# A change to a kernel

A Trainium2 kernel in Tile. Each change is traced through the code before it is run; then its result is given, and at the end why.

## The inputs

From the reference program:

~~~python
D_MODEL = 1024
BATCH = 1
SEQ = 256
DEPTH = 1
D_MIX = D_MODEL
MLSTM_HEADS = 4
MLSTM_DQK = D_MODEL // 16
MLSTM_DV = D_MODEL // 8
GDN_HEADS = 4
GDN_DK = D_MODEL // 8
GDN_DV = D_MODEL // 8
CONV_K = 4
CHUNK = 64
GATE_SOFTCAP = 15.0
ML_QK = MLSTM_HEADS * MLSTM_DQK
ML_V = MLSTM_HEADS * MLSTM_DV
GD_QK = GDN_HEADS * GDN_DK
GD_V = GDN_HEADS * GDN_DV
SPLIT_SIZES = (ML_QK, ML_QK, ML_V, ML_V, MLSTM_HEADS, MLSTM_HEADS,
               GD_QK, GD_QK, GD_V, GD_V, GDN_HEADS, GDN_HEADS)
SPLIT_OFFSETS = tuple(int(o) for o in np.cumsum(SPLIT_SIZES)[:-1])
D_IN_PROJ = int(sum(SPLIT_SIZES))
N_MEM = 256
XA_HEADS = 4
XA_DH = D_MODEL // XA_HEADS
N_EXPERTS = 32
TOP_K = 4
D_EXPERT = D_MODEL
SWIGLU_LIMIT = 7.0
SWIGLU_ALPHA = 1.702
MOE_BLOCK = 256
DEEPNORM_ALPHA = (2.0 * DEPTH) ** 0.25
DEEPNORM_BETA = (8.0 * DEPTH) ** -0.25
LN_EPS = 1e-5
NORM_EPS = 1e-6
kernel_name = 'hybrid_mlstm_gdn_memxattn_moe_deepnorm'
~~~

The reference program's inputs, by name, type and shape:

~~~text
x: float32 [1, 256, 1024]
mem: float32 [1, 256, 1024]
w_in: float32 [1, 1024, 3600]
mlstm_b_i: float32 [1, 4]
mlstm_b_f: float32 [1, 4]
mlstm_norm_w: float32 [1, 512]
gdn_conv_w: float32 [1, 4, 1536]
gdn_a_log: float32 [1, 4]
gdn_dt_bias: float32 [1, 4]
gdn_norm_w: float32 [1, 128]
w_out: float32 [1, 1024, 1024]
ln1_g: float32 [1, 1024]
ln1_b: float32 [1, 1024]
xa_wq: float32 [1, 1024, 1024]
xa_wk: float32 [1, 1024, 1024]
xa_wv: float32 [1, 1024, 1024]
xa_wo: float32 [1, 1024, 1024]
ln2_g: float32 [1, 1024]
ln2_b: float32 [1, 1024]
router_w: float32 [1, 1024, 32]
router_b: float32 [1, 32]
exp_w_gu: float32 [1, 32, 1024, 2048]
exp_b_gu: float32 [1, 32, 2048]
exp_w_down: float32 [1, 32, 1024, 1024]
exp_b_down: float32 [1, 32, 1024]
ln3_g: float32 [1, 1024]
ln3_b: float32 [1, 1024]
~~~

## The kernel

This version passes the check below. Parts that the changes do not touch are left out, as marked.

~~~python
import math
from contextlib import ExitStack
import concourse.bass as bass
import concourse.tile as tile
from concourse import mybir
from concourse.masks import make_identity
from concourse._compat import with_exitstack
F32 = mybir.dt.float32
F32R = mybir.dt.float32r
BF16 = mybir.dt.bfloat16
I32 = mybir.dt.int32
U32 = mybir.dt.uint32
# ... lines 13 to 15 left out
P = 128
D = 1024
KT = 8
T = 256
NH = 4
NE = 32
SLOTS = 64
ALPHA = 2.0 ** 0.25
LN_EPS = 1e-5
NORM_EPS = 1e-6
BIG = 1.0e30
OFF = 10000.0
# ... lines 28 to 34 stand in the diff
EARLY = 3
SLOTS2 = ("mth", "mtl", "kTh", "kTl", "vmh", "vml")
class Lanes:
    def __init__(self):
        self.now, self.lanes = 0.0, []
    def add(self, gen, delay=0.0):
        self.lanes.append([self.now + delay, gen])
    def run(self, main):
        blocked = None
        while True:
            lane = next((l for l in self.lanes if l[0] <= self.now), None)
            if lane is not None:
                self.step(lane)
            elif blocked is None or blocked():
# ... lines 49 to 57 left out
            else:
                self.now = min(l[0] for l in self.lanes)
    def step(self, lane):
        try:
            busy, later = next(lane[1])
            self.now += busy
            lane[0] = self.now + later
        except StopIteration:
            self.lanes.remove(lane)
    def drain(self):
        while self.lanes:
            lane = min(self.lanes, key=lambda l: l[0])
            self.now = max(self.now, lane[0])
            self.step(lane)
# ... lines 72 to 77 left out
class InOrder:
    def __init__(self, tc, eng):
        self.tc, self.eng = tc, eng
    def __getattr__(self, n):
        f = getattr(self.eng, n)
        return lambda *a, **k: self.tc.keep_in_program_order(f(*a, **k))
@with_exitstack
def kernel_body(
    ctx: ExitStack,
    tc: tile.TileContext,
    x, x_t, mem_t, w_in, small, mlstm_norm_w, gdn_norm_w, w_out, ln1_g, ln1_b, xa_wq, xa_wk, xa_wv, xa_wo, ln2_g, ln2_b, ln2_c,
# ... lines 89 to 92 left out
    slots=SLOTS,
):
# ... lines 95 to 98 left out
    psp = ctx.enter_context(tc.tile_pool(name="psp", bufs=1, space=bass.MemoryType.PSUM))
    def psum(name):
        return psp.tile([P, 512], F32, tag="tr", name=name, bufs=2)
# ... lines 102 to 106 left out
    rings = [ctx.enter_context(tc.tile_pool(name="ring0", bufs=RINGS[0], side="left"))]
    taken2 = []
    def chunk(name, r=0):
        if r == 2:
            taken2.append(name)
            return at([P, 2048], SLOTS2[(len(taken2) - 1) % 6], name=name)
        return rings[r].tile([P, 2048], F32, tag=f"w{r}", name=name)
    com = ctx.enter_context(tc.tile_pool(name="com", bufs=1, side="left"))
    cw_s = ExitStack()
    cw = cw_s.enter_context(tc.tile_pool(name="cw", bufs=1, side="left"))
    mix_s = ExitStack()
    mix = mix_s.enter_context(tc.tile_pool(name="mix", bufs=1, side="right"))
    def ct(shape, tag, dtype=F32, name=None, bufs=None):
        return com.tile(shape, dtype, tag=tag, name=name or tag, bufs=bufs)
    def wt(shape, tag, dtype=F32, name=None, bufs=None):
        return cw.tile(shape, dtype, tag=tag, name=name or tag, bufs=bufs)
    def ft(shape, tag, dtype=F32, name=None, bufs=None):
        return mix.tile(shape, dtype, tag=tag, name=name or tag, bufs=bufs)
    pin = tc.keep_in_program_order
    lanes = Lanes()
    x2d = ct([P, 2, D], "x")
    x_sb = [x2d[:, c, :] for c in range(2)]
    xs = (ct([P, KT, T], "xth", F32R), ct([P, KT, T], "xtl", F32R))
    xt_in = chunk("xt_in").rearrange("p (k t) -> p k t", k=KT)
# ... lines 131 to 135 left out
    nc.scalar.activation(junk0, junk0, AF.Tanh)
    pin(nc.scalar.dma_start(sml, small))
# ... lines 138 to 141 left out
    mixed2 = wt([P, 2, D], "mixed")
    msl = wt([P, KT, T], "otl", F32R, "msl")
    gph, gpl = (wt([P, 2, KT, 4, 32], "whl", F32R, n, bufs=3)[:, 0] for n in ("gph", "gpl"))
    nc.gpsimd.memset(gph.bitcast(F32), 0.0)
    nc.gpsimd.memset(gpl.bitcast(F32), 0.0)
# ... lines 147 to 227 stand in the diff
        return psp.tile([P, 512], F32, tag="sv", name=name, bufs=4)
    def transpose_split(src, c, xs, bank=psum, qs=(0, 1), later=0.0):
        for q in qs:
            ps = bank("ps_tr")
            pv = ps.rearrange("p (k t) -> p k t", k=4)
            for i in range(4):
                k = q * 4 + i
                nc.tensor.transpose(pv[:, i, :], src[:, k * P:k * P + P], ident)
            nc.scalar.activation(xs[0][:, q * 4:q * 4 + 4, c * P:c * P + P], pv, AF.Copy)
            nc.vector.tensor_sub(xs[1][:, q * 4:q * 4 + 4, c * P:c * P + P], pv,
                                 xs[0][:, q * 4:q * 4 + 4, c * P:c * P + P])
# ... lines 239 to 253 left out
    def v4(a):
        return a.rearrange("p (h s) -> p h s", h=NH)
    def bc2(m):
        return m.unsqueeze(1).to_broadcast([P, 2, P])
    def bc4(m):
        return m.unsqueeze(1).to_broadcast([P, NH, P])
    done = set()
    def wait(*flags):
        while not all(f in done for f in flags):
            yield 0.0, 0.4
# ... lines 264 to 271 left out
    for lv in range(7):
# ... lines 273 to 275 left out
        masks.append(m)
# ... lines 277 to 304 left out
    warm = sv("ps_warm")
    for _ in range(WARM):
        nc.tensor.matmul(warm[:, 0:P], ident, ident, start=True, stop=True)
    for q in range(4):
        qs = slice(2 * q, 2 * q + 2)
        pin(nc.scalar.activation(xs[0][:, qs, :], xt_in[:, qs, :], AF.Copy))
        pin(nc.vector.tensor_sub(xs[1][:, qs, :], xt_in[:, qs, :], xs[0][:, qs, :]))
        if q == 0:
            pin(nc.scalar.activation(gph[:, :, :, 0:4], gst, AF.Copy))
            pin(nc.vector.tensor_sub(gpl[:, :, :, 0:4], gst, gph[:, :, :, 0:4]))
    def gates():
# ... lines 316 to 347 left out
        for c in range(2):
            cs = slice(c * P, c * P + P)
# ... lines 350 to 361 left out
        for c in range(2):
            cs = slice(c * P, c * P + P)
# ... lines 364 to 376 left out
    k0 = ft([P, NH, P], "k0")
# ... lines 378 to 384 left out
    rq = ft([P, 2, NH], "rq")
# ... lines 386 to 392 left out
        nc.scalar.activation(y, ps, AF.Copy, scale=convw[:, 3, blk:blk + 1])
# ... lines 394 to 398 left out
    def post_k(hp):
        def lane(ps):
            for j in range(2):
                h = hp * 2 + j
                conv_silu(ps[:, j * T:j * T + T], 4 + h, kT[h])
                yield 0.0, 1.2
            done.add(f"k{hp}")
            yield from wait("gates")
            pt = psum("ps_t")
            for j in range(2):
                nc.tensor.transpose(pt[:, j * P:j * P + P], kT[hp * 2 + j][:, 0:P], ident)
            yield 0.43, 0.2
            for j in range(2):
                h = hp * 2 + j
                nc.scalar.activation(k0[:, h, :], pt[:, j * P:j * P + P], AF.Copy, scale=kend[:, h:h + 1])
        return lane
    def post_v(hp):
        def lane(ps):
            ys = []
            for j in range(2):
                h = hp * 2 + j
                y = ft([P, T], ("r_t", "r_e")[j], name="vy")
                conv_silu(ps[:, j * T:j * T + T], 8 + h, y)
                ys.append(y)
                yield 0.0, 1.2
            yield from wait("rk")
            pt = psum("ps_t")
            ptv = pt.rearrange("p (j c f) -> p j c f", j=2, c=2)
            for j in range(2):
                for c in range(2):
                    nc.tensor.transpose(ptv[:, j, c, :], ys[j][:, c * P:c * P + P], ident)
            yield 0.86, 0.2
            for j in range(2):
                h = hp * 2 + j
                for c in range(2):
                    nc.scalar.activation(bv[c][:, h, :], ptv[:, j, c, :], AF.Copy, scale=rk[:, c, h:h + 1])
            yield 0.0, 0.8
            done.add(f"v{hp}")
        return lane
    def post_q(hp):
        def lane(ps):
            if not ps_q2:
                ps_q2.append(psum("ps_q2"))
            for j in range(2):
                h = hp * 2 + j
                conv_silu(ps[:, j * T:j * T + T], h, qT[h])
                sq = ft([P, T], "r_f", name="sq")
                nc.gpsimd.tensor_tensor(sq, qT[h], qT[h], ALU.mult)
                yield 0.0, 2.0
                nc.tensor.matmul(ps_q2[0][h * 32:h * 32 + 32, 0:T], ones_c, sq, start=True, stop=True)
                yield 0.2, 0.0
            done.add(f"q{hp}")
            if hp == 1:
                q2 = ft([P, T], "r_f", name="q2")
                nc.vector.tensor_copy(q2, ps_q2[0][:, 0:T])
                yield 0.0, 0.6
                pt = psum("ps_t")
                for c in range(2):
                    nc.tensor.transpose(pt[:, c * P:c * P + P], q2[:, c * P:c * P + P], ident)
                yield 0.43, 0.2
                nc.vector.tensor_scalar(rqa, pt[:, 0:T].rearrange("p (c h r) -> p c h r", c=2, h=NH)[:, :, :, 0],
                                        NORM_EPS, float(P), ALU.add, ALU.mult)
                rsqrt(rq, rqa, rqt)
        return lane
    QD, Nm = [None, None], [None, None]
    def gdn_prepare():
        yield from wait("gates")
        du_l, dl_l, pk_l = [], [], []
        for c in range(2):
            cs = slice(c * P, c * P + P)
# ... lines 469 to 489 left out
        yield from wait("k0", "k1")
        for c in range(2):
            cs = slice(c * P, c * P + P)
# ... lines 493 to 526 left out
        yield from wait("q0", "q1")
        for h in range(NH):
            nc.gpsimd.tensor_tensor(qe[:, h, :], qe[:, h, :], qT[h][:, P:T], ALU.mult)
        for c in range(2):
            cs = slice(c * P, c * P + P)
# ... lines 532 to 544 left out
    def solve(c):
        nn = Nm[c]
        X, Y = XY[c]
        def diag(t, lv, pr=None):
# ... lines 549 to 551 left out
            part = list(v.ap[0])
# ... lines 553 to 556 left out
        no = ft([P, 2, P], "no", bufs=3)
# ... lines 558 to 563 left out
        no = ft([P, 2, P], "no", bufs=3)
# ... lines 565 to 568 left out
        for lv in range(1, 7):
# ... lines 570 to 576 left out
            nc.scalar.activation(w1.rearrange("p r s -> p (r s)"), pw[:, 0:T], AF.Copy)
# ... lines 578 to 581 left out
            pu = sv("ps_u")
            js = slice(64, P) if lv == 6 else slice(0, P)
            pv = pu.rearrange("p (o r s) -> p o r s", o=2, r=2)
            ydv = yd.rearrange("p (r s) -> p r s", r=2)
            for pr in range(2):
                nc.tensor.matmul(pv[:, 0, pr, js], ydv[:, pr, :], w1[:, pr, js], start=True, stop=True)
            for pr in range(2):
                nc.tensor.matmul(pv[:, 1, pr, js], w1[:, pr, :], ydv[:, pr, js], start=True, stop=True)
            for i, t in enumerate((X, Y)):
                if lv < 6:
                    nc.vector.tensor_tensor(diag(t, lv), diag(t, lv), packed(pu[:, i * T:i * T + T], lv), ALU.subtract)
                else:
                    nc.vector.tensor_tensor(t[:, 1, :, js], t[:, 1, :, js], pv[:, i, :, js], ALU.subtract)
            yield 0.86 if lv < 6 else 0.43, 0.2
        yield 0.0, 0.5
        done.add(f"um{c}")
    def um(c, h):
        return XY[c][h % 2][:, 1, h // 2, :]
    mixed = [mixed2[:, c, :] for c in range(2)]
    zg = [ft([P, 512], f"zg{c}") for c in range(2)]
    gnw = ft([P, P], "gnw")
    pin(nc.scalar.dma_start(gnw, gdn_norm_w.to_broadcast([P, P])))
    mnw = ft([P, 512], "mnw")
    pin(nc.scalar.dma_start(mnw, mlstm_norm_w.to_broadcast([P, 512])))
    def head_out(c, po_h, dn, gate, col0, hs, flags):
        k = len(hs)
        ss = ft([P, 4], "ho_s", bufs=2)
        f2 = ft([P, 4], "ho_f", bufs=2)
        t2 = ft([P, 4], "ho_t", bufs=2)
        jk = ft([P, P], "junk", bufs=2)
        for i in range(k):
            nc.scalar.activation(jk, po_h(i), AF.Square, scale=dn[:, i:i + 1], accum_out=ss[:, i:i + 1])
        yield 0.0, 0.8
        nc.vector.tensor_scalar(ss[:, 0:k], ss[:, 0:k], 1.0 / P, NORM_EPS, ALU.mult, ALU.add)
        rsqrt(f2[:, 0:k], ss[:, 0:k], t2[:, 0:k])
        nc.vector.tensor_tensor(f2[:, 0:k], f2[:, 0:k], dn, ALU.mult)
        yield 0.0, 2.0
        yield from wait(*flags)
        for i, h in enumerate(hs):
            nc.vector.scalar_tensor_tensor(mixed[c][:, col0 + h * P:col0 + h * P + P], po_h(i), f2[:, i:i + 1],
                                           gate[:, h * P:h * P + P], ALU.mult, ALU.mult)
        yield 0.0, 0.3 * k
    def gdn_states():
        yield from wait("um0", "v0", "v1")
# ... lines 626 to 629 left out
        pv = sv("ps_v0")
        for h in range(NH):
            nc.tensor.matmul(pv[:, h * P:h * P + P], um(0, h), bv[0][:, h, :], start=True, stop=True)
        nc.scalar.activation(vn0, v4(pv), AF.Copy)
        yield 0.86, 0.6
        pss = sv("ps_s1")
        for h in range(NH):
            nc.tensor.matmul(pss[:, h * P:h * P + P], k0[:, h, :], vn0[:, h, :], start=True, stop=True)
        nc.scalar.activation(s1, v4(pss), AF.Copy)
        yield 0.86, 0.6
        pp = sv("ps_p1")
        for h in range(NH):
            nc.tensor.matmul(pp[:, h * P:h * P + P], kT[h][:, P:T], s1[:, h, :], start=True, stop=True)
        yield 0.86, 0.1
        yield from wait("um1", "qd")
        for h in range(NH):
            nc.vector.scalar_tensor_tensor(rr[:, h, :], pp[:, h * P:h * P + P], nbeg[:, h:h + 1], bv[1][:, h, :],
                                           ALU.mult, ALU.add)
        po0 = sv("ps_o0")
# ... lines 649 to 651 left out
        pv1 = sv("ps_v1")
        for h in range(NH):
            nc.tensor.matmul(pv1[:, h * P:h * P + P], um(1, h), rr[:, h, :], start=True, stop=True)
        nc.scalar.activation(vn1, v4(pv1), AF.Copy)
        yield 0.86, 0.6
        po1 = sv("ps_o1")
        for h in range(NH):
            nc.tensor.matmul(po1[:, h * P:h * P + P], qe[:, h, :], s1[:, h, :], start=True, stop=False)
            nc.tensor.matmul(po1[:, h * P:h * P + P], QD[1][:, h, :], vn1[:, h, :], start=False, stop=True)
# ... lines 661 to 682 stand in the diff
    mv = [ft([P, NH, P + 1], f"mv{c}") for c in range(2)]
    og = [ft([P, 512], f"og{c}") for c in range(2)]
    for c in range(2):
        nc.gpsimd.memset(mv[c][:, :, P:P + 1], 1.0)
    def post_mt(dst, sc, flag):
        def lane(ps):
            nc.scalar.activation(dst.rearrange("p j t -> p (j t)"), ps, AF.Copy, scale=sc)
# ... lines 690 to 715 stand in the diff
            h = hp * 2 + j
            nc.tensor.matmul(pcm[:, j * T:j * T + T], ident[0:64, h:h + 1].to_broadcast([64, P]), RD, start=True, stop=True)
            yield 0.43, 0.2
            cm = pcm[:, j * T:j * T + T]
            sd = ft([P, 3, P], "sd", bufs=2)
# ... lines 721 to 723 left out
            nc.scalar.activation(sd, sd, AF.Exp, scale=-1.0)
            sds.append(sd)
        psts = [sv("ps_st"), sv("ps_st")]
        for s0 in range(2):
            for j, pst in enumerate(psts):
                rows = slice(j * 64, j * 64 + 64)
                nc.tensor.matmul(pst[:, s0 * T:s0 * P + T], mkT[rows, hp, s0 * P:s0 * P + P], mqT[rows, hp, s0 * P:T],
                                 start=True, stop=True)
        yield 0.64, 0.5
        for j, pst in enumerate(psts):
            nc.vector.tensor_tensor(sds[j], sds[j], pst[:, 0:3 * P].rearrange("p (b t) -> p b t", b=3), ALU.mult)
        yield 0.0, 0.6
        po = [sv("ps_mo0"), sv("ps_mo1")]
        pov = [p_[:, 0:2 * (P + 1)].rearrange("p (h d) -> p h d", h=2) for p_ in po]
        for j in range(2):
            h = hp * 2 + j
            nc.tensor.matmul(pov[0][:, j, :], sds[j][:, 0, :], mv[0][:, h, :], start=True, stop=True)
            nc.tensor.matmul(pov[1][:, j, :], sds[j][:, 1, :], mv[0][:, h, :], start=True, stop=False)
            nc.tensor.matmul(pov[1][:, j, :], sds[j][:, 2, :], mv[1][:, h, :], start=False, stop=True)
        yield 1.3, 0.2
        for c in range(2):
            dn = ft([P, 2], "dn", bufs=2)
            d1 = pov[c][:, :, P:P + 1].rearrange("p h o -> p (h o)")
            nc.vector.tensor_scalar(dn, d1, -1.0, None, ALU.mult)
            nc.vector.tensor_tensor(dn, dn, d1, ALU.max)
# ... lines 749 to 755 stand in the diff
        for c in range(2):
            yield from wait(*[(f, c) for f in flags])
            if not ms:
                ms.append(rings[0].tile([P, KT, T], F32R, tag="w0", name="msh"))
                ms.append(msl)
            yield from transpose_split(mixed[c], c, ms, qs=(q,))
        yield 0.0, 0.6
        done.add(("mixed", q))
    lanes.add(gates(), 0.0)
    lanes.add(solve_start(), 0.0)
    lanes.add(gdn_prepare(), 0.1)
    lanes.add(gdn_states(), 0.1)
    lanes.add(mlstm_pair(0), 0.1)
    lanes.add(mlstm_pair(1), 0.1)
# ... lines 770 to 809 stand in the diff
        mv_ = ct([P, 2], "ln_mv", bufs=2)
        va = ct([P, 1], "ln_va", bufs=2)
        rs = ct([P, 1], "ln_rs", bufs=2)
        rt = ct([P, 1], "ln_rt", bufs=2)
        nc.vector.bn_aggr(mv_, st[:, c].rearrange("p a b -> p (a b)"))
        nc.vector.tensor_scalar(va, mv_[:, 1:2], LN_EPS, None, ALU.add)
        rsqrt(rs, va, rt)
        o = x_sb[c]
        yield 0.0, 2.0
        for q in range(2):
            qs = slice(q * 512, q * 512 + 512)
            nc.vector.scalar_tensor_tensor(o[:, qs], o[:, qs], mv_[:, 0:1], g[:, qs], ALU.subtract, ALU.mult)
            nc.vector.scalar_tensor_tensor(o[:, qs], o[:, qs], rs, b[:, qs], ALU.mult, ALU.add)
            yield 0.0, (3.0, 6.0)[q]
        done.add((flag, c))
# ... lines 825 to 836 stand in the diff
    mix_s.close()
    rings.append(ctx.enter_context(tc.tile_pool(name="ring1", bufs=RINGS[1], side="right", reuse_waits="tile")))
    rings.append(None)
    att = ctx.enter_context(tc.tile_pool(name="att", bufs=1, side="right", reuse_waits="tile"))
    def at(shape, tag, dtype=F32, name=None, bufs=None):
        return att.tile(shape, dtype, tag=tag, name=name or tag, bufs=bufs)
    loads = [("gu", 0, k) for k in range(KT - 2)]
    for e in range(1, n_experts):
        loads += [("gu", e, k) for k in range(KT)]
        if e < n_experts - 1:
            loads += [("dn", e - 1, i) for i in range(4)]
    loads += [("dn", e, i) for i in range(4) for e in (n_experts - 2, n_experts - 1)]
# ... lines 849 to 852 left out
    def prefetch(n):
        while n_loaded[0] < min(n, len(loads)):
            kind, e, i = loads[n_loaded[0]]
            t = chunk(f"{kind}{e}_{i}", slot_of[n_loaded[0] % len(slot_of)])
# ... lines 857 to 863 left out
            else:
                tv = t.rearrange("p (o k f) -> p o k f", o=2, k=KT)
                src = exp_w_down[0, e].rearrange("(k p) (o f) -> p o k f", p=P, o=2)[:, :, :, i * P:i * P + P]
                for ks in (slice(0, 4), slice(4, 8)) if (e, i) == (n_experts - 1, 3) else (slice(0, KT),):
                    for o in range(2):
                        last_load[:] = [nc.sync.dma_start(tv[:, o, ks], src[:, o, ks])]
    jobs = []
    kTm = [at([P, KT, T], t, F32R) for t in ("kTh", "kTl")]
    mem_sb = chunk("mem").rearrange("p (k t) -> p k t", k=KT)
    nc.sync.dma_start(mem_sb, mem_t.rearrange("(k p) t -> p k t", p=P))
    mts = (at([P, KT, T], "mth", F32R), at([P, KT, T], "mtl", F32R))
    vm = [at([P, 2, D], t, F32R) for t in ("vmh", "vml")]
    xs1 = []
    qTm = []
    oth = []
    for q in range(2):
        qs = slice(q * 4, q * 4 + 4)
        nc.scalar.activation(mts[0][:, qs, :], mem_sb[:, qs, :], AF.Copy)
        nc.gpsimd.tensor_sub(mts[1][:, qs, :], mem_sb[:, qs, :], mts[0][:, qs, :])
    def x1_transposed():
        for c in range(2):
            yield from wait(("x1", c))
            tap("x1", x_sb[c], slice(c * P, c * P + P))
            if c == 0:
                xs1.extend(xs_pair())
            yield from transpose_split(x_sb[c], c, xs1, later=0.8)
        yield 0.0, 0.6
        done.add("x1t")
    def in_parts(parts, ps):
        nc.scalar.activation(parts[0], ps, AF.Copy)
        nc.vector.tensor_sub(parts[1], ps, parts[0])
    def product_in_parts(o, a, b, start, stop):
        for i, (u, v) in enumerate(((0, 0), (0, 1), (1, 0))):
            nc.tensor.matmul(o, a[u], b[v], start=start and i == 0, stop=stop and i == 2)
    def post_km(j):
        def lane(ps):
            in_parts([a[:, 2 * j:2 * j + 2, :].rearrange("p j t -> p (j t)") for a in kTm], ps)
# ... lines 901 to 912 stand in the diff
            qTm = at([P, 2, T], "qT", F32R), at([P, 2, T], "pr", F32R, "qTl", bufs=2)
            in_parts([a.rearrange("p j t -> p (j t)") for a in qTm], ps)
            yield 0.0, 1.6
            ps_s = sv("ps_s")
            for c in range(2):
# ... lines 918 to 920 left out
            done.add(f"s{h}")
# ... lines 922 to 927 left out
            for c in range(2):
                nc.scalar.activation(pr[:, c, :], ps_s[:, c * T:c * T + T], AF.Exp, bias=mx[:, c:c + 1], scale=1.0 / 16.0,
# ... lines 930 to 937 left out
            for c in range(2):
                for m in range(2):
                    nc.tensor.transpose(ptv[:, m, c * P:c * P + P], pr[:, c, m * P:m * P + P], ident)
            yield 0.86, 0.2
# ... lines 942 to 948 stand in the diff
                f = h * 2 + i
                for m in range(2):
                    product_in_parts(pov[:, i, :], [a[:, m, f * P:f * P + P] for a in vm], [a[:, m, :] for a in pT], m == 0, m == 1)
            yield 1.3, 0.2
            if not oth:
                for t in ("mixed", "otl"):
                    both = wt([P, 2, 4, T], t, F32R, "oth")
                    oth.append((both[:, 0], both[:, 1]))
            hi, lo = (a[:, h % 2 * 2:h % 2 * 2 + 2, :] for a in oth[h // 2])
            nc.scalar.activation(hi, pov, AF.Copy)
            nc.vector.tensor_sub(lo, pov, hi)
            yield 0.0, 1.2
# ... lines 961 to 987 stand in the diff
        prefetch(RINGS[1] + EARLY + 2)
        yield from wait("q3")
        for k, tag in ((KT - 2, "xth"), (KT - 1, "xtl")):
            weights["gu", 0, k] = ct([P, 2048], tag, name=f"gu0_{k}")
            nc.sync.dma_start(weights["gu", 0, k], gu_src(0, k))
        yield from wait("s0", "s1", "s2", "s3")
        prefetch(RINGS[1] + EARLY + 4)
        for n, flags in ((5, (("wxo01", 0), ("wxo01", 1))), (7, ("o0", "o1", "o2", "o3")),
                         (8, (("wxo10", 0), ("wxo10", 1))), (9, (("wxo11", 0), ("wxo11", 1)))):
            yield from wait(*flags)
            prefetch(RINGS[1] + EARLY + n)
            if n == 7:
                pin(nc.scalar.activation(junk, eps, AF.Sqrt))
    norm_2 = []
    lanes.add(x1_transposed())
    lanes.add(slots_free())
# ... lines 1004 to 1008 left out
    nc.sync.dma_start(rb, router_b.to_broadcast([P, NE]))
# ... lines 1010 to 1013 left out
    before = at([P, P], "before")
# ... lines 1015 to 1017 left out
    nc.gpsimd.affine_select(before, before, pattern=[[1, P]], compare_op=ALU.is_gt, fill=0.0, base=0, channel_multiplier=-1)
# ... lines 1019 to 1028 left out
    def router_start():
        nc.gpsimd.memset(eps, LN_EPS)
        gb = at([P, 2, T], "pr", name="gb", bufs=2)
        part = at([P, 2, NE], "lgs", name="part")
        for i in (1, 0):
            g = rw if i == 0 else gb[:, 1].rearrange("p (k e) -> p k e", k=KT)
            nc.gpsimd.tensor_tensor(g, rw, lnc[:, i, :].unsqueeze(2).to_broadcast([P, KT, NE]), ALU.mult)
            nc.vector.tensor_reduce(part[:, i], g.rearrange("p k e -> p e k"), AX.X, ALU.add)
        yield 0.0, 4.0
        ps = sv("ps_lb")
        nc.tensor.matmul(ps[:, 0:2 * NE], ones1.to_broadcast([P, P]), part.rearrange("p i e -> p (i e)"), start=True, stop=True)
        yield 0.2, 0.2
        nc.scalar.activation(sums[:, 0], ps[:, 0:NE], AF.Copy)
        nc.vector.tensor_tensor(sums[:, 1], ps[:, NE:2 * NE], rb, ALU.add)
    def logits(c, j):
        yield from wait(("res", id(st2), j, c))
        if not pl:
            pl.extend([sv("ps_l0"), sv("ps_l1")])
        pt = psum("ps_tr")
        pv = pt[:, 0:2 * P].rearrange("p (i t) -> p i t", i=2)
        for i in range(2):
            nc.tensor.transpose(pv[:, i, :], x_sb[c][:, (2 * j + i) * P:(2 * j + i) * P + P], ident)
        nT = at([P, 2, T], "pr", name="xT", bufs=2)[:, 0].rearrange("p (i t) -> p i t", i=2)
        nc.scalar.activation(nT, pv, AF.Copy)
# ... lines 1053 to 1058 left out
    def norm2(c):
        o, hs = x_sb[c], [slice(h * 512, h * 512 + 512) for h in range(2)]
        yield from wait(("res", id(st2), 3, c))
        g2, b2 = norm_2
        mv_, va, rs, t, sd, nm = (at([P, n], "ln_" + x, bufs=2) for x, n in
                                  (("mv", 2), ("va", 1), ("rs", 1), ("rt", 1), ("sd", 1), ("nm", 1)))
        nc.vector.bn_aggr(mv_, st2[:, c].rearrange("p a b -> p (a b)"))
# ... lines 1066 to 1068 left out
        if c == 1:
            done.add("norm2")
        while n_l[c] < KT:
# ... lines 1072 to 1090 left out
        if c == 0:
            yield from wait("norm2")
# ... lines 1093 to 1102 left out
        if c == 1:
            yield from wait(("rank", 0))
# ... lines 1105 to 1124 left out
        ps = sv("ps_warm")
# ... lines 1126 to 1142 left out
    rings.append(ctx.enter_context(tc.tile_pool(name="ring3", bufs=RINGS[3], side="left", reuse_waits="tile")))
# ... lines 1144 to 1149 left out
    lanes.drain()
# ... lines 1151 to 1168 left out
        for q, ps in enumerate(banks):
# ... lines 1170 to 1228 left out
        ps = psum("ps_gp")
# ... lines 1230 to 1235 left out
    def gate_up(sel, xe, w, fills={}, in_order=False):
        pgu = [psp.tile([P, 512], F32, tag="pp", name=n, bufs=2) for n in ("ps_glu", "ps_lin")]
        bs = at([P, 2, T], "pT", F32R, "bs", bufs=2)[:, 0]
        nc.scalar.activation(bs.rearrange("p (q s) -> p q s", q=4), sel.unsqueeze(2).to_broadcast([P, 4, 64]), AF.Copy)
        for k in range(KT):
            for i in range(2):
                for h in range(2):
                    c0 = i * 1024 + h * 512
# ... lines 1244 to 1258 left out
        nc.scalar.activation(th, gl, AF.Tanh, scale=0.851)
# ... lines 1260 to 1263 left out
        ps = psum("ps_at")
# ... lines 1265 to 1276 left out
        py = psum("ps_y")
# ... lines 1278 to 1297 left out
    last = n_experts - 1
# ... lines 1299 to 1341 left out
    def down_columns(b, i):
        cs = slice(i * P, i * P + P)
        w = weights["dn", last - 1 + b, i].rearrange("p (o k f) -> p o k f", o=2, k=KT)
        rows = [rows_of(b, h) for h in range(2)]
        py = [psum("ps_y"), pp("ps_y")]
# ... lines 1347 to 1353 left out
    def scatter_columns(i):
        cs = slice(i * P, i * P + P)
# ... lines 1356 to 1364 left out
    ps = psum("ps_warm")
# ... lines 1366 to 1432 left out
    hs = [slice(h * 512, h * 512 + 512) for h in range(2)]
# ... lines 1434 to 1456 left out
def _layouts(inputs):
# ... lines 1458 to 1462 left out
    gates = [w[:, c:c + NH] for c in (C_IF + NH, C_BA + NH, C_IF, C_BA)]
# ... lines 1464 to 1471 left out
def kernel(**inputs):
# ... lines 1473 to 1479 left out
    for name, a in _layouts(inputs).items():
        arrays[f"in_{name}_dram"] = a
        args.append(nc.dram_tensor(f"in_{name}_dram", a.shape, _mybir.dt.from_np(a.dtype), kind="ExternalInput").ap())
    for i, (shape, dtype) in enumerate(_OUTS):
        dt = _mybir.dt.from_np(_np.dtype(dtype))
        args.append(nc.dram_tensor(f"out_{i}_dram", shape, dt, kind="ExternalOutput").ap())
# ... lines 1486 to 1490 left out
~~~

## The check

Each version is built for the chip and then run in the instruction-level simulator with its race detector on. The run must end, and the outputs must be finite and agree with the reference within bounds. A version can fail by a data race, a semaphore race, a deadlock, NaN or inf, wrong values, a read of memory that it has not written, or a refusal by the build. The simulator fills memory that was never written with NaN and refuses most reads of bytes that still belong to an earlier tile. Tile gives a tile its slot at its first write; tiles of one tag take their slots in the order in which the code first writes them, while other ready work may be reordered; a deadlock over slots is found when the kernel is built. The race detector takes semaphore waits and drains, with what follows from them, as order. Queue order serves between TensorE's matmuls and transposes, except in the row-tile case below; on another engine it does not order a compute instruction's write after an earlier compute instruction's read, whatever the distance. It also counts as data races, when nothing orders them, two engines on one PSUM bank and 32-partition quadrant, reads included; two matmuls from different row tiles of one tiling mode into one bank and quadrant; and two Pool instructions in which different Q7 cores both read or both write the same 16 partitions, the cores being counted from each operand's start partition. A wait on an engine's compute instruction covers its earlier compute instructions. Most reads of SBUF or PSUM bytes last written under another tensor's name are refused, padding included.

## Change 1, to the kernel above

~~~diff
--- before.py
+++ after.py
@@ -28,7 +28,7 @@
 RSQRT_MAGIC = 1597463007.0
 C_MLQ, C_MLK, C_MLV, C_MLO = 0, 256, 512, 1024
 C_IF, C_GQ, C_GK, C_GV, C_GZ, C_BA = 1536, 1544, 2056, 2568, 3080, 3592
-ORDER = "gk0 mv0 gk1 mk0 mq0 gq0 gv0 mo0 mv1 gv1 gz0 gq1 mo1 gz1"
+ORDER = "gk0 mv gk1 mk0 mq0 gq0 gv0 mo gv1 gq1 gz"
 N_WARM3 = 5
 RINGS = (6, 3, 6, 5)
 WARM = 10
@@ -147,81 +147,84 @@
     class Block:
         def __init__(self, src, c0, name, then=None, rows=None):
             self.src, self.c0, self.name, self.then, self.rows = src, c0, name, then, rows
+            self.parts = [None, None]
         def load(self):
             if self.rows is not None:
                 self.tv = chunk(self.name).rearrange("p (k c) -> p k c", k=4)
                 nc.sync.dma_start(self.tv, self.src[0, self.rows * 512:self.rows * 512 + 512, self.c0:self.c0 + 512]
                                   .rearrange("(k p) c -> p k c", p=P))
-                self.parts = [None, None]
-                return
-            self.tv = chunk(self.name).rearrange("p (k c) -> p k c", k=KT)
-            for ks in [slice(k, k + 2) for k in (0, 2, 4, 6)] if self.name == "gk0" else (slice(0, KT),):
-                nc.sync.dma_start(self.tv[:, ks, :],
-                                  self.src[0, ks.start * P:ks.stop * P, self.c0:self.c0 + 256].rearrange("(k p) c -> p k c", p=P))
+            else:
+                self.tv = chunk(self.name).rearrange("p (k c) -> p k c", k=KT)
+                for ks in [slice(k, k + 2) for k in (0, 2, 4, 6)] if self.name == "gk0" else (slice(0, KT),):
+                    nc.sync.dma_start(self.tv[:, ks, :], self.src[0, ks.start * P:ks.stop * P, self.c0:self.c0 + 256]
+                                      .rearrange("(k p) c -> p k c", p=P))
             if self.then is not None:
                 self.then()
-            self.parts = [None, None]
-        def split(self, hf):
-            if self.parts[hf] is not None:
-                return
-            both = wt([P, 2, 4, 256], "whl", F32R, bufs=3)
+        def split(self, i):
+            n, w = (4, 256) if self.rows is None else (2, 512)
+            both = wt([P, 2, n, w], "whl", F32R, bufs=3)
             hi, lo = both[:, 0], both[:, 1]
-            eng = nc.gpsimd if self.name in pool_split and hf == 1 else nc.vector
-            for ks in (slice(0, 2), slice(2, 4)) if self.name == "gk0" else (slice(0, 4),):
-                src = self.tv[:, hf * 4:hf * 4 + 4][:, ks] if self.rows is None else self.tv[:, :, hf * 256:hf * 256 + 256]
-                i = nc.scalar.activation(hi[:, ks], src, AF.Copy)
-                j = eng.tensor_sub(lo[:, ks], src, hi[:, ks])
+            eng = nc.gpsimd if self.name in pool_split and i == 1 else nc.vector
+            for ks in (slice(0, 2), slice(2, 4)) if self.name == "gk0" else (slice(0, n),):
+                src = self.tv[:, i * n:i * n + n][:, ks]
+                u = nc.scalar.activation(hi[:, ks], src, AF.Copy)
+                v = eng.tensor_sub(lo[:, ks], src, hi[:, ks])
                 if self.name == "gk0":
-                    pin(i)
-                    pin(j)
-            self.parts[hf] = (hi, lo)
-            done.add((self.name, hf))
+                    pin(u)
+                    pin(v)
+            self.parts[i] = (hi, lo)
+            done.add((self.name, i))
     pool_split = ("gk1", "mk0", "gv0", "mq0", "gv1", "gq0", "gq1", "wk0", "wk1")
     def products(pieces):
-        blocks = []
+        blocks, cuts = [], []
         for p in pieces:
             if p["blk"] not in blocks:
                 blocks.append(p["blk"])
+            if (p["blk"], p["part"]) not in cuts:
+                cuts.append((p["blk"], p["part"]))
         loaded, cut, banks = [0], [0], {}
         def ahead(i):
-            n = blocks.index(pieces[min(i, len(pieces) - 1)]["blk"])
+            n = blocks.index(cuts[min(i, len(cuts) - 1)][0])
             while loaded[0] < len(blocks) and loaded[0] <= n + RINGS[0] - 2:
                 blocks[loaded[0]].load()
                 loaded[0] += 1
-            while cut[0] < len(pieces) and cut[0] <= i + (2 if i else 1):
-                pieces[cut[0]]["blk"].split(pieces[cut[0]]["part"])
+            while cut[0] < len(cuts) and cut[0] <= i + (2 if i else 1):
+                blk, part = cuts[cut[0]]
+                blk.split(part)
                 cut[0] += 1
-        for n, p in enumerate(pieces):
-            blk, hf, fresh = p["blk"], p["hf"], False
+        for p in pieces:
+            blk, i, fresh = p["blk"], cuts.index((p["blk"], p["part"])), False
             if p["ready"] is not None and not p["ready"]():
-                ahead(n - 1)
+                ahead(i - 1)
                 yield p["ready"]
-            ahead(n)
+            ahead(i)
             if p["key"] not in banks:
                 banks[p["key"]], fresh = p["bank"]("pp_" + blk.name), True
             ps = banks[p["key"]]
             xh, xl = p["xs"]()
             wh, wl = blk.parts[p["part"]]
-            for j in p["js"]:
-                o = ps[:, j * T:j * T + T]
+            c = p["c"]
+            for j in (0, 1) if c is None else (c,):
                 js = slice(j * P, j * P + P)
-                for k4 in range(4):
-                    k = hf * 4 + k4
-                    kx = k if blk.rows is None else k4
-                    if p["feat"]:
-                        a = (wh[:, k4, js], wl[:, k4, js], xh[:, kx, :], xl[:, kx, :])
+                for k_ in range(4 if c is None else 2):
+                    k = p["k0"] + k_
+                    kx = k - p["kx"]
+                    if c is None:
+                        o = ps[:, j * T:j * T + T]
+                        a = (wh[:, k_, js], wl[:, k_, js], xh[:, kx, :], xl[:, kx, :])
                     else:
-                        a = (xh[:, kx, js], xl[:, kx, js], wh[:, k4, :], wl[:, k4, :])
+                        o = ps
+                        a = (xh[:, kx, js], xl[:, kx, js], wh[:, k_, :], wl[:, k_, :])
                     nc.tensor.matmul(o, a[0], a[2], start=fresh, stop=False, skip_group_check=True)
                     fresh = False
                     nc.tensor.matmul(o, a[0], a[3], start=False, stop=False, skip_group_check=True)
                     nc.tensor.matmul(o, a[1], a[2], start=False, stop=(k == KT - 1), skip_group_check=True)
                     if p["fine"]:
-                        yield 0.32
+                        yield 0.65
                 if not p["fine"]:
                     yield 1.28
-            for lane in p["after"]:
-                lanes.add(lane(ps), 0.3)
+            if p["after"] is not None:
+                lanes.add(p["after"](ps), 0.3)
     def pp(name):
         return psp.tile([P, 512], F32, tag="pp", name=name, bufs=2)
     def sv(name):
@@ -661,22 +664,20 @@
         done.add("gdn_banks")
         yield 1.7, 0.1
         for c, po in enumerate((po0, po1)):
-            yield from head_out(c, lambda i: po[:, i * P:i * P + P], rq[:, c, :], zg[c], 512, range(NH), ("z0", "z1"))
+            yield from head_out(c, lambda i: po[:, i * P:i * P + P], rq[:, c, :], zg[c], 512, range(NH), (f"z{c}",))
             done.add(("gdn", c))
-    def post_z(j):
+    def post_z(c):
         def lane(ps):
-            if j == 0:
+            if c == 0:
                 nc.gpsimd.tensor_scalar(gnw, gnw, 0.5, None, ALU.mult)
-            for c in range(2):
-                zs = zg[c][:, j * 256:j * 256 + 256]
-                z = ps[:, c * T:c * T + T]
+            nc.vector.tensor_tensor(v4(zg[c]), v4(ps), bc4(gnw), ALU.mult)
+            for h in range(2):
+                hs = slice(h * 256, h * 256 + 256)
                 t = ft([P, T], "cv_s", name="zt", bufs=2)
-                nc.scalar.activation(t, z, AF.Tanh, scale=0.5)
-                nc.vector.tensor_tensor(zs.rearrange("p (h d) -> p h d", h=2), z.rearrange("p (h d) -> p h d", h=2),
-                                        gnw.unsqueeze(1).to_broadcast([P, 2, P]), ALU.mult)
-                nc.vector.scalar_tensor_tensor(zs, t, 1.0, zs, ALU.add, ALU.mult)
+                nc.scalar.activation(t, ps[:, hs], AF.Tanh, scale=0.5)
+                nc.vector.scalar_tensor_tensor(zg[c][:, hs], t, 1.0, zg[c][:, hs], ALU.add, ALU.mult)
             yield 0.0, 1.0
-            done.add(f"z{j}")
+            done.add(f"z{c}")
         return lane
     mkT = ft([P, 2, T], "mkT")
     mqT = ft([P, 2, T], "mqT")
@@ -690,26 +691,23 @@
             yield 0.0, 0.6
             done.add(flag)
         return lane
-    def post_mv(j):
+    def post_mv(c):
         def lane(ps):
-            for c in range(2):
-                nc.scalar.activation(mv[c][:, 2 * j:2 * j + 2, 0:P],
-                                     ps[:, c * T:c * T + T].rearrange("p (h d) -> p h d", h=2), AF.Copy)
+            nc.scalar.activation(mv[c][:, :, 0:P], v4(ps), AF.Copy)
             yield 0.0, 0.6
-            done.add(f"mv{j}")
+            done.add(f"mv{c}")
         return lane
-    def post_mo(j):
+    def post_mo(c):
         def lane(ps):
-            js = slice(j * 256, j * 256 + 256)
-            nc.gpsimd.tensor_scalar(mnw[:, js], mnw[:, js], 0.5, None, ALU.mult)
-            for c in range(2):
-                nc.scalar.activation(og[c][:, js], ps[:, c * T:c * T + T], AF.Tanh, scale=0.5)
-                nc.vector.scalar_tensor_tensor(og[c][:, js], og[c][:, js], 1.0, mnw[:, js], ALU.add, ALU.mult)
+            if c == 0:
+                nc.gpsimd.tensor_scalar(mnw, mnw, 0.5, None, ALU.mult)
+            nc.scalar.activation(og[c], ps, AF.Tanh, scale=0.5)
+            nc.vector.scalar_tensor_tensor(og[c], og[c], 1.0, mnw, ALU.add, ALU.mult)
             yield 0.0, 1.0
-            done.add(f"mo{j}")
+            done.add(f"mo{c}")
         return lane
     def mlstm_pair(hp):
-        yield from wait("gates", "mq", "mk", f"mv{hp}")
+        yield from wait("gates", "mq", "mk", "mv0", "mv1")
         sds = []
         pcm = sv("ps_cm")
         for j in range(2):
@@ -749,7 +747,7 @@
             nc.vector.tensor_tensor(dn, dn, em[c][:, hp * 2:hp * 2 + 2], ALU.max)
             nc.vector.reciprocal(dn, dn)
             yield 0.0, 0.8
-            yield from head_out(c, lambda i: pov[c][:, i, 0:P], dn, og[c], 0, (hp * 2, hp * 2 + 1), (f"mo{hp}",))
+            yield from head_out(c, lambda i: pov[c][:, i, 0:P], dn, og[c], 0, (hp * 2, hp * 2 + 1), (f"mo{c}",))
             done.add((f"ml{hp}", c))
     ms = []
     def mixed_transposed(q, flags):
@@ -770,40 +768,49 @@
     lanes.add(mixed_transposed(0, ("ml0", "ml1")), 0.1)
     lanes.add(mixed_transposed(1, ("gdn",)), 0.1)
     jobs = []
-    def piece(blk, hf, xs_, feat, after=(), ready=None, bank=pp, js=(0, 1)):
-        jobs.append(dict(blk=blk, hf=hf, part=hf, key=blk, xs=xs_, feat=feat, after=after, ready=ready, bank=bank, js=js,
-                         fine=False))
-    def job(src, c0, name, xs_, feat, post, ready=None, then=None, bank=pp):
+    def piece(blk, part, key, k0, xs_, c=None, kx=0, after=None, ready=None, bank=pp, fine=False):
+        jobs.append(dict(blk=blk, part=part, key=key, k0=k0, xs=xs_, c=c, kx=kx, after=after, ready=ready, bank=bank, fine=fine))
+    def job(src, c0, name, xs_, post, ready=None, then=None, bank=pp):
         blk = Block(src, c0, name, then)
-        piece(blk, 0, xs_, feat, ready=ready, bank=bank)
-        piece(blk, 1, xs_, feat, (post,))
-    xs_of_x = lambda: xs
+        for i in range(2):
+            piece(blk, i, blk, 4 * i, xs_, after=post if i else None, ready=None if i else ready, bank=bank)
+    def wide(blk, xs_, c, part, after=None, **kw):
+        last = blk.rows == 1 and part == 1
+        piece(blk, part, (id(blk.src), blk.c0, c), blk.rows * 4 + part * 2, xs_, c, after=after if last else None, **kw)
+    def wide_job(src, c0, name, xs_, post, then=None, bank=pp):
+        for r in range(2):
+            blk = Block(src, c0, f"{name}{r}", then if r else None, rows=r)
+            for c in range(2):
+                for part in range(2):
+                    wide(blk, xs_, c, part, post(c), bank=bank)
     of_x = {}
     for j in range(2):
-        of_x[f"gk{j}"] = C_GK, True, post_k(j)
-        of_x[f"gv{j}"] = C_GV, True, post_v(j)
-        of_x[f"gq{j}"] = C_GQ, True, post_q(j)
-        of_x[f"gz{j}"] = C_GZ, False, post_z(j)
-        of_x[f"mv{j}"] = C_MLV, False, post_mv(j)
-        of_x[f"mo{j}"] = C_MLO, False, post_mo(j)
-    of_x["mk0"] = C_MLK, True, post_mt(mkT, 1.0, "mk")
-    of_x["mq0"] = C_MLQ, True, post_mt(mqT, 0.125, "mq")
+        of_x[f"gk{j}"] = C_GK + j * 256, post_k(j)
+        of_x[f"gv{j}"] = C_GV + j * 256, post_v(j)
+        of_x[f"gq{j}"] = C_GQ + j * 256, post_q(j)
+    of_x["gz"] = C_GZ, post_z
+    of_x["mv"] = C_MLV, post_mv
+    of_x["mo"] = C_MLO, post_mo
+    of_x["mk0"] = C_MLK, post_mt(mkT, 1.0, "mk")
+    of_x["mq0"] = C_MLQ, post_mt(mqT, 0.125, "mq")
     for i, n in enumerate(ORDER.split()):
-        c0, feat, post = of_x[n]
-        job(w_in, c0 + int(n[2]) * 256, n, lambda: xs, feat, post,
-            then=(lambda: nc.sync.dma_start(x2d, x[0].rearrange("(c p) f -> p c f", p=P))) if i == 7 else None)
+        c0, post = of_x[n]
+        (job if len(n) == 3 else wide_job)(
+            w_in, c0, n, lambda: xs, post,
+            then=(lambda: nc.sync.dma_start(x2d, x[0].rearrange("(c p) f -> p c f", p=P))) if n == "gv0" else None)
     def bcast(src, tag):
         t = ct([P, D], tag)
         pin(nc.scalar.dma_start(t, src.to_broadcast([P, D])))
         return t
-    def post_res(j, st, cs=(0, 1)):
+    def post_res(jp, st, c):
         def lane(ps):
-            js = slice(j * 256, j * 256 + 256)
-            for c in cs:
-                nc.vector.scalar_tensor_tensor(x_sb[c][:, js], x_sb[c][:, js], ALPHA, ps[:, c * T:c * T + T], ALU.mult, ALU.add)
+            for j in (2 * jp, 2 * jp + 1):
+                js = slice(j * 256, j * 256 + 256)
+                nc.vector.scalar_tensor_tensor(x_sb[c][:, js], x_sb[c][:, js], ALPHA, ps[:, j % 2 * 256:j % 2 * 256 + 256],
+                                               ALU.mult, ALU.add)
                 nc.vector.bn_stats(st[:, c, j, :], x_sb[c][:, js])
                 done.add(("res", id(st), j, c))
-            yield 0.0, 0.7 * len(cs)
+            yield 0.0, 1.4
         return lane
     def layer_norm(c, st, g, b, flag):
         yield from wait(*[("res", id(st), j, c) for j in range(4)])
@@ -825,12 +832,14 @@
     g1 = bcast(ln1_g, "lng")
     b1 = bcast(ln1_b, "lnb")
     st1 = ct([P, 2, 4, 6], "ln_st")
-    wouts = [Block(w_out, j * 256, f"wout{j}") for j in range(4)]
+    wouts = [[Block(w_out, jp * 512, f"wout{hf}{jp}", rows=hf) for jp in range(2)] for hf in range(2)]
     for hf in range(2):
-        for j in range(4):
-            flag = ("mixed", 1) if hf else "gdn_banks" if j == 2 else ("mixed", 0)
-            piece(wouts[j], hf, lambda: ms, False, (post_res(j, st1),) if hf else (),
-                  (lambda f: lambda: f in done)(flag), pp if j < 2 else sv)
+        for jp in range(2):
+            flag = ("mixed", 1) if hf else "gdn_banks" if jp else ("mixed", 0)
+            for c in range(2):
+                for part in range(2):
+                    wide(wouts[hf][jp], lambda: ms, c, part, post_res(jp, st1, c), ready=(lambda f: lambda: f in done)(flag),
+                         bank=sv if jp else pp)
     lanes.add(layer_norm(0, st1, g1, b1, "x1"))
     lanes.add(layer_norm(1, st1, g1, b1, "x1"))
     lanes.run(products(jobs))
@@ -901,12 +910,14 @@
             yield 0.0, 0.6
             done.add(f"km{j}")
         return lane
-    def post_vm(j):
-        def lane(ps):
-            in_parts([a[:, :, j * 256:j * 256 + 256] for a in vm], ps.rearrange("p (c t) -> p c t", c=2))
-            yield 0.0, 0.6
-            done.add(f"vm{j}")
-        return lane
+    def post_vm(jp):
+        def post(c):
+            def lane(ps):
+                in_parts([a[:, c, jp * 512:jp * 512 + 512] for a in vm], ps)
+                yield 0.0, 0.6
+                done.update((f"vm{2 * jp}{c}", f"vm{2 * jp + 1}{c}"))
+            return lane
+        return post
     def post_qm(h):
         def lane(ps):
             done.add(f"q{h}")
@@ -942,7 +953,7 @@
             pT = [at([P, 2, T], "pT", F32R, bufs=2) for _ in range(2)]
             in_parts(pT, ptv)
             yield 0.0, 1.4
-            yield from wait(f"vm{h}")
+            yield from wait(f"vm{h}0", f"vm{h}1")
             po = sv("ps_o")
             pov = po.rearrange("p (i t) -> p i t", i=2)
             for i in range(2):
@@ -961,27 +972,28 @@
             done.add(f"o{h}")
         return lane
     for j in range(4):
-        job(xa_wk, j * 256, f"wk{j}", lambda: mts, True, post_km(j), bank=sv)
-    for j in range(4):
-        job(xa_wv, j * 256, f"wv{j}", lambda: mts, False, post_vm(j), bank=sv)
+        job(xa_wk, j * 256, f"wk{j}", lambda: mts, post_km(j), bank=sv)
+    for jp in range(2):
+        wide_job(xa_wv, jp * 512, f"wv{jp}", lambda: mts, post_vm(jp), bank=sv)
     for h in range(NH):
-        job(xa_wq, h * 256, f"wq{h}", lambda: xs1, True, post_qm(h), lambda: "x1t" in done,
+        job(xa_wq, h * 256, f"wq{h}", lambda: xs1, post_qm(h), lambda: "x1t" in done,
             then=(lambda: prefetch(RINGS[1] + EARLY)) if h == 0 else None)
     st2 = ct([P, 2, 4, 6], "ln_st", name="st2")
     wxo = [[Block(xa_wo, jp * 512, f"wxo{hf}{jp}", rows=hf) for jp in range(2)] for hf in range(2)]
-    def piece_xo(hf, j, c=None):
-        js = (0, 1) if c is None else (c,)
+    def piece_xo(hf, jp, c, part):
         ready = (lambda: all(f"o{h}" in done for h in (2 * hf, 2 * hf + 1)))
-        jobs.append(dict(blk=wxo[hf][j // 2], hf=hf, part=j % 2, key=("wxo", j), xs=lambda: oth[hf], feat=False,
-                         after=(post_res(j, st2, js),) if hf else (), ready=ready, bank=pp if j < 2 else sv, js=js, fine=True))
-    for j in range(4):
-        piece_xo(0, j)
-    piece_xo(1, 0)
+        wide(wxo[hf][jp], lambda: oth[hf], c, part, post_res(jp, st2, c), kx=4 * hf, ready=ready, bank=sv if jp else pp, fine=True)
+    for jp in range(2):
+        for c in range(2):
+            for part in range(2):
+                piece_xo(0, jp, c, part)
     for c in range(2):
-        for j in range(1, 4):
-            piece_xo(1, j, c)
+        piece_xo(1, 0, c, 0)
+    for c in range(2):
+        for jp, part in ((0, 1), (1, 0), (1, 1)):
+            piece_xo(1, jp, c, part)
     def slots_free():
-        yield from wait("x1t", "vm0", "vm1", "vm2", "vm3")
+        yield from wait("x1t", *[f"vm{h}{c}" for h in range(NH) for c in range(2)])
         for src, tag in ((ln2_g, "lng"), (ln2_b, "lnb")):
             norm_2.append(ct([P, D], tag))
             nc.sync.dma_start(norm_2[-1], src.to_broadcast([P, D]))
~~~

### Trace

1. The diff, hunk by hunk.
- `ORDER`: mv, mo and gz become single entries.
- `Block.load`/`split`: row blocks are cut into two parts of [P,2,512]; column blocks keep [P,4,256]. Tag `whl`, bufs=3; ring tag `w0`.
- `products`: cuts are listed apart from pieces; `c`, `k0` and `kx` choose operands. Banks come from `pp` or `sv`.
- `post_z`, `post_mv`, `post_mo`: one lane per token half c instead of one per 256 columns, and the flags follow. `mlstm_pair` waits on both mv flags, and the mo wait is by c.
- `piece`, `job`, `wide`, `wide_job`, `of_x`: new builders. `post_res` works per (jp, c).
- `wouts`: four row blocks. `post_vm`, the vm flags and the wv jobs are by c. `piece_xo` gets parts.

2. Shapes of a wide piece. `both = wt([P, 2, n, w], "whl", ...)` with (2,512) holds 2048 elements, as (4,256) does. The matmul is `xh[:, kx, js]` (128 columns) against `wh[:, k_, :]` (512 columns) into `o = ps`, 512 fp32, one bank. Block r=0 part 0 gives k=0,1; r=1 part 1 gives k=6,7 and stop at 7. For wxo hf=1, `kx=4 * hf` gives k=4..7 and kx=0..3 inside `oth[1]`. These are legal and in range.

3. Accumulation flags. Key `(id(blk.src), blk.c0, c)` gives one bank per c. The first write has start=True over all 512 columns, and the later ones add. A column block starts at j=0 and its first write to j=1 finds clear bits, so it overwrites; the Trainium skill's page on PSUM gives that rule. No bank holds two groups that both use start.

4. `whl` with three buffers: can cut 3 starve? Trip through mv, cuts 2 to 5: c0/part0 (i=2) splits cut 4, c0/part1 (i=3) splits cut 5, which needs cut 2's slot, and c1/part0 still has to read cut 2. That matmul needs cut 2 and a `pp` bank, not cut 5. The bank is gk0's, freed by `conv_silu`. No cycle there, only a stall. Last trip, wxo1x: part 0 is consumed by both c before the fourth cut is made; the other three stay live in three slots.

5. Gates and values. `post_z` halves `gnw` at c==0 only, then multiplies z by it, then by (tanh+1). `post_mo` also halves `mnw` at c==0 only, then multiplies (tanh+1) by it. `post_mv` fills `mv[c][:, :, 0:P]`, four heads. `head_out` for c reads `zg[c]` or `og[c]` after `z{c}` or `mo{c}`. `post_res` takes columns `j % 2 * 256`. The vm flags `vm{2jp}{c}`, `vm{2jp+1}{c}` cover all eight names waited for. Values agree.

6. `mlstm_pair` and its timing. Formerly pair 0 waited on `mv0` and pair 1 on `mv1`, with mv1 late in `ORDER`, after mo0. Now both wait on `"gates", "mq", "mk", "mv0", "mv1"`. In the new order (gk0 mv gk1 mk0 mq0) the mq flag comes after mv, so both lanes have the same last condition. Each polls with `yield 0.0, 0.4`. What do they share? Among others, `sd`, bufs=2, and `sv`, bufs=4.

7. Lane times by hand, with 0 as pair 0's pass through the wait. Pair 0 writes pcm0 j=0 and yields 0.43, 0.2, so it is due at 0.63. Pair 1 passes its wait within 0.4, writes pcm1 j=0, now 0.86, due 1.06. Pair 0 writes its first sd (s00) and pcm0 j=1, now 1.29, due 1.49. Pair 1, due 1.06, writes s10 and pcm1 j=1, now 1.72, due 1.92. Pair 0 writes s01, then its two `ps_st` banks, now 2.36, due 2.86. Pair 1, due 1.92, writes s11 and its two `ps_st` banks. Only later does pair 0 reach `po = [sv("ps_mo0"), sv("ps_mo1")]`. Other lanes add time between, but the polling offset is smaller than a pair's step from s00 to s01.

8. First-write order is therefore: sd: s00, s10, s01, s11. sv: pcm0, pcm1, st0a, st0b, st1a, st1b, mo0a, mo0b. Two sd slots hold s00 and s10. s01 needs one of them released. The last readers of s00 are pair 0's matmuls `sds[j][:, 0, :]` and following, into mo0a/mo0b; s10's are pair 1's, into its own mo banks, which come still later in sv.

9. Can mo0a get an sv slot without s01?
- pcm0 holds the j=1 half, which `cm = pcm[:, j * T:...]` hands to the s01 computation. Lines 721 to 723 are left out, but `cm` is defined only for them.
- pcm1 is held the same way for s11.
- st0a is read by the multiply into s00, which can run; its slot goes to st1a. st1a is read into s10 and frees for st1b.
- st0b is read by `sds[j]` with j=1, that is s01, and stays.
- st1b is read into s11, and stays.

Four slots are held: pcm0, pcm1, st0b, st1b. mo0a has none. s01 waits on mo0a's matmul, and mo0a waits on s01 through pcm0 or st0b. Taking a later tile first is excluded, because tiles of one tag are first written in code order. Solve or gdn tiles of tag sv that fall between can only queue in the same four slots. The cycle stands.

10. Would the order have been safe with the pairs apart? Pair 0 alone: s00, s01; pcm0, st0a, st0b, then mo0a in the fourth slot and mo0b in pcm0's. It closes. So the danger comes from the shared wait of step 6.

11. Remaining places. Ring `w0`: 14 blocks before w_out, as before; at the w_out stall n=13 and loads reach 17, and msh follows in gz0's slot, whose splits are already written. wxo keeps two pp and two sv banks open, the old count. wxo names `("wxo01", 0)` and its fellows are added by `split`. `then` for wq0 still fires once. Nothing here fails earlier.

12. Weighing. Arithmetic, flags and shapes close. The one finding is a slot cycle between `sd` and `sv`, caused by both pairs starting on the same flag. It does not depend on run-time timing, since the lane interleaving fixes code order. The residual doubt is the unseen lines 49 to 57 and 721 to 723. The forecast is a deadlock over slots, found at the build.

Verdict before the run: it deadlocks (chance of passing: 10 in 100).

### Result

The version deadlocked.

~~~text
DeadlockException: Deadlock detected!
Tile lng_2452 (needed by I-2453, InstDMACopy from kernel.py::999) is waiting for a slot of tag 'lng' (without tag= or offset=, a tile's tag is its name) of pool 'com' (bufs=1); all of that tag's slots are held by lng_210.
Tile lnb_2454 (needed by I-2455, InstDMACopy from kernel.py::999) is waiting for a slot of tag 'lnb' (without tag= or offset=, a tile's tag is its name) of pool 'com' (bufs=1); all of that tag's slots are held by lnb_212.
Tile no_883 (needed by I-884, InstTensorTensor from kernel.py::83) is waiting for a slot of tag 'no' (without tag= or offset=, a tile's tag is its name) of pool 'mix' (bufs=3); all of that tag's slots are held by no_781, no_824, no_865.
Tile sd_799 (needed by I-800, InstTensorScalarPtr from kernel.py::719) is waiting for a slot of tag 'sd' (without tag= or offset=, a tile's tag is its name) of pool 'mix' (bufs=2); all of that tag's slots are held by sd_787, sd_793.
Tile ps_mo0_841 (needed by I-843, InstMatmult from kernel.py::738) is waiting for a slot of tag 'sv' of pool 'psp' (bufs=4); all of that tag's slots are held by ps_cm_783, ps_cm_785, ps_st_805, ps_st_816.
Tile whl_1468 (needed by I-1469, InstActivation from kernel.py::170) is waiting for a slot of tag 'whl' (without tag= or offset=, a tile's tag is its name) of pool 'cw' (bufs=3); all of that tag's slots are held by whl_1266, whl_1356, whl_1411.
Tile pp_gz0_1509 (needed by I-1510, InstMatmult from kernel.py::218) is waiting for a slot of tag 'pp' of pool 'psp' (bufs=2); all of that tag's slots are held by pp_gq1_1414, pp_gv1_1295.
If the tiles on a line above must be live at the same time, raise bufs= for their tag or give some of them another tag.
  line 1498, in kernel: with _tile.TileContext(nc) as tc:
~~~

## Trying a fix

Steps 6 to 9 found it. `sd_799` is s01, blocked by s00 and s10 (`sd_787`, `sd_793`); `ps_mo0_841` is mo0a, blocked by `ps_cm_783`, `ps_cm_785`, `ps_st_805`, `ps_st_816`. The repair must restore the stagger between pairs; the other tiles likely wait behind this cycle.

~~~diff
--- before.py
+++ after.py
@@ -708,5 +708,5 @@
         return lane
     def mlstm_pair(hp):
-        yield from wait("gates", "mq", "mk", "mv0", "mv1")
+        yield from wait("gates", "mq", "mk", "mv0", "mv1", *([("ml0", 1)] if hp else []))
         sds = []
         pcm = sv("ps_cm")
~~~

Pair 1 now emits its tiles after pair 0's last reads, so s01 gets the second `sd` slot and mo0a an `sv` slot. Waiting for `("ml0", 1)` also keeps pair 1 from filling `sv` while pair 0 waits for `mo1`. Even beside two banks held by `gdn_states`, pair 1 closes in two slots. The risk is a hidden fault: `mo0b` is held until `mo1` while solve uses two banks, and left-out lines may add order. A pass is likelier. Chance of passing: 73 in 100.

The patched version passed the check.

The run confirms that holding pair 1 back until `("ml0", 1)` removes the deadlock and that no later fault stops this version in the check; the patched version was not run on a chip. The patch cures the fault for the check and keeps the new layout. The flag orders the code as it is written and is itself no wait on an engine: pair 1's instructions now stand after pair 0's last `head_out` in code order. The try was too strict in saying that the repair must restore the stagger. By the count of step 9, a third `sd` slot would let s01 be written, which frees pcm0 and then st0b for mo0a and mo0b; the message also names a larger `bufs=` or another tag. Neither was run. No run tested whether an earlier flag would do, or any hunk alone.

## Why change 1 failed

Tile's rule decides: tiles of one tag are first written in code order, so a later tile cannot pass one that has no slot, and the cycle is found at the build. Before the change, pair 1 waited for `mv1`, which came after gq0, gv0 and mo0 in `ORDER`; that kept its first writes behind those of pair 0.

On a chip. The build stops while the instructions are being ordered, so no program exists and nothing reaches a chip.

The trace in hindsight. The forecast was right, and steps 6 to 9 decided it, by the true cause. Recounted, the lane times in step 7 (0.63, 1.06, 1.49, 1.92, 2.86) hold. Step 9 rested on left-out lines for the read of `cm`; the message, with both `ps_cm` tiles held, bears that reading out. Step 10 holds as well: with the pairs apart, the patched version builds. Step 11 put `msh` in gz0's slot without replaying the lanes. `msh` waits only for `("ml0", 0)` and `("ml1", 0)`, which need `mo0`, and mo now stands before gv1, gq1 and gz in `ORDER`, so nothing printed shows that it comes after the loads of w_out. The result did not turn on this.

To carry over. When a change alters the order in which lanes write tiles of a tag with few slots, as a changed flag can, replay the lanes' steps and write out the first-write order per tag. Then check whether each lane can still reach the readers that free its slots.
